# A change to a kernel

A Trainium2 kernel in raw Bass. Each change is traced through the code before it is run; then its result is given, and at the end why.

## The inputs

From the reference program:

~~~python
D_MODEL = 1024
BATCH = 1
SEQ = 256
DEPTH = 1
GRID_W = 64
CTX_LEN = 256
EPS = 1e-6
ROPE_THETA = 10000.0
Q_BLOCK = 128
DIFF_HEADS = 4
DIFF_HEAD_DIM = 64
DIFF_V_DIM = 2 * DIFF_HEAD_DIM
DIFF_WIDTH = DIFF_HEADS * DIFF_V_DIM
DIFF_SCALE = DIFF_HEAD_DIM ** -0.5
MLA_HEADS = 4
MLA_NOPE = 128
MLA_ROPE = 64
MLA_V = 128
MLA_Q_RANK = 256
MLA_KV_RANK = 128
MLA_WIDTH = MLA_HEADS * MLA_V
MLA_SCALE = (MLA_NOPE + MLA_ROPE) ** -0.5
MIX_WIDTH = DIFF_WIDTH + MLA_WIDTH
ROPE_PAIRS = DIFF_HEAD_DIM // 4
IN_SPLITS = (DIFF_HEADS * 2 * DIFF_HEAD_DIM,
             DIFF_HEADS * 2 * DIFF_HEAD_DIM,
             DIFF_HEADS * DIFF_V_DIM,
             MLA_Q_RANK,
             MLA_KV_RANK,
             MLA_ROPE)
IN_COLS = sum(IN_SPLITS)
N_EXPERTS = 32
TOP_K = 4
D_FF = 1024
SWIGLU_LIMIT = 7.0
SWIGLU_ALPHA = 1.702
MOE_BLOCK = 128
POOL_WINDOWS = (2, 4, 8, 16)
POOL_GROUP = D_MODEL // 8
POOL_WIDTH = len(POOL_WINDOWS) * POOL_GROUP
DIL_HEADS_PER_GROUP = 4
S5_CH = 16
def setup_inputs(seed=0):
    out = dict(first_inputs(seed))
    for name, value in second_inputs(seed + 1).items():
        if name != "x":
            out[name + "_2"] = value
    return out
def setup_inputs(seed=0):
    import zlib
    import numpy as np
    out = dict(_drawn_inputs(seed))
    spreads = {}
    factors = {'attn_norm_w': 3.099,
     'q_norm_w': 8.0,
     'kv_norm_w': 8.0,
     'lambda_q1': 3.338,
     'lambda_q2': 200.0,
     'lambda_k2': 3.135,
     'subln_w': 3.532,
     'router_b': 10.663,
     'b1': 8.0,
     'b2': 8.0,
     'attn_norm_g_2': 4.152,
     'pool_scale_2': 6.681,
     's5_a_re_2': 64.0,
     's5_a_im_2': 31.4,
     's5_log_dt_2': 33.096,
     's5_b_re_2': 43.752,
     's5_b_im_2': 44.896,
     's5_c_re_2': 44.16,
     's5_c_im_2': 43.416,
     'ffn_norm_g_2': 13.331,
     'final_norm_g_2': 22.829,
     'rel_bias_2': 3.505}
    for name, (base, spread) in spreads.items():
        noise = np.random.default_rng([zlib.crc32(name.encode()), seed]).standard_normal(out[name].shape)
        drawn = base * np.exp(spread * noise) if base else spread * noise
        out[name] = jnp.asarray(drawn.astype(out[name].dtype))
    for name, factor in factors.items():
        out[name] = (out[name] * factor).astype(out[name].dtype)
    return out
~~~

## The kernel

This version passes the check below. Parts that the changes do not touch are left out, as marked.

~~~python
from contextlib import ExitStack
import concourse.bass as bass
from concourse import mybir
ALU = mybir.AluOpType
ACT = mybir.ActivationFunctionType
F32 = mybir.dt.float32
AX_X = mybir.AxisListType.X
EPS = 1e-6
NS = 8
NX = 7
N1 = 4
SLOT = 2048
WHOLE = [(0, 1), (2, 3), (4, 5), (6, 7), (NS + 6, NS + 5), (NS + 4, NS + 3), (NS + 2, NS + 1), (NS + NX, NS + NX + 1), (NS + NX + 2, NS + NX + 3)]
NE = 32
S = 128
BIG = 1.0e30
PAR = {}
CST = {}
def _table(into, rows):
    at = 0
    for name, n in rows:
        into[name] = (at, at + n)
        at += n
    return at
PAR_N = _table(PAR, [("c2", 16), ("b_ada", 48), ("attn_w", 8), ("qn_w", 2), ("kvn_w", 1), ("sub_w", 1),
                     ("ffn_w", 8), ("fin_w", 8), ("attn2_w", 8), ("ffn2_w", 8), ("fin2_w", 8), ("lam", 4),
                     ("b1", 512), ("pscale", 4), ("s5_are", 16), ("s5_aim", 16), ("s5_ldt", 16), ("s5_d", 4)])
CST_N = _table(CST, [("ident", 128), ("ones", 128), ("rot", 128), ("cos", 256), ("sin", 256), ("m01", 384), ("mneg", 384), ("inv", 1024),
                     ("tri", 128), ("before", 128), ("iota", 2 * S), ("eps", 1)])
class Waits:
    def __init__(self, eng):
        self.eng, self.seen = eng, {}
    def copy(self):
        one = Waits(self.eng)
        one.seen = dict(self.seen)
        return one
    def wait_ge(self, sem, value):
        if value > self.seen.get(id(sem), 0):
            self.eng.wait_ge(sem, value)
            self.seen[id(sem)] = value
class Order:
    def __init__(self, waits, sem):
        self.waits, self.sem, self.n = waits, sem, 0
    def count(self, ins):
        ins.then_inc(self.sem, 1)
        self.n += 1
        return self.n
    def wait(self):
        self.waits.wait_ge(self.sem, self.n)
class Group:
    def __init__(self, bank, n, room, use):
        self.bank, self.n, self.room, self.use = bank, n, room, use
class Load:
    def __init__(self, slot, fill, after, src, m, n, rank=None, added=0, part=None):
        self.added, self.part, self.slots = added, part, None
        self.slot, self.fill, self.after, self.src, self.m, self.n, self.rank = slot, fill, after, src, m, n, rank
class Plan:
    def __init__(self, slots):
        self.n, self.uses, self.groups, self.parts, self.ticks, self.ups = 0, [0] * 8, {}, {}, {}, {}
        self.slots, self.turn, self.fills, self.spent_at = list(slots), 0, {}, {}
        self.added_at = {}
        self.loads, self.weights, self.open, self.homes, self.held = [], {}, {}, [], []
    def rotate(self, banks):
        self.banks, self.at = list(banks), -1
    def next_bank(self):
        self.at += 1
        return self.banks[self.at % len(self.banks)]
    def group(self, key, bank=None, moved=True, parts=1):
        bank = self.next_bank() if bank is None else bank
        self.n += parts
        room = self.uses[bank]
        self.uses[bank] += 1 if moved else 0
        self.groups[key] = Group(bank, self.n, room, self.uses[bank])
        return bank
    def part(self, key, parts):
        self.n += parts
        self.parts[key] = self.n
    def tick(self, name, key):
        self.ups[name] = self.ups.get(name, 0) + 1
        self.ticks[name, key] = self.ups[name]
    def load(self, src, m, n, rank=None, slot=None):
        if slot is None:
            slot = self.slots[self.turn % len(self.slots)]
            self.turn += 1
        self.fills[slot] = self.fills.get(slot, 0) + 1
        self.loads.append(Load(slot, self.fills[slot], self.spent_at.get(slot, 0), src, m, n, rank, self.added_at.pop(slot, 0)))
        return self.loads[-1]
    def weight(self, key, src, n, per=4, homes=None):
        k = src.shape[0] // 128
        self.weights[key] = (per, [self.load(src[a * 128:(a + min(per, k - a)) * 128, :], min(per, k - a), n, None, homes and homes[a // per]) for a in range(0, k, per)])
    def home(self):
        self.turn += 1
        return self.homes[(self.turn - 1) % len(self.homes)]
    def part_load(self, home, src, rank, part):
        slots = home if part is None else home[part:part + 1]
        first = slots[0]
        self.fills[first] = self.fills.get(first, 0) + 1
        after = max(self.spent_at.get(i, 0) for i in slots)
        self.loads.append(Load(first, self.fills[first], after, src, len(slots), SLOT, rank, 0, part))
        self.loads[-1].slots = slots
        return self.loads[-1]
    def blocks(self, keys, srcs, ranks, homes, halves=False):
        if halves:
            made = [[self.part_load(h, src, rank, part) for h, src, rank in zip(homes, srcs, ranks)] for part in range(2)]
            for key, *loads in zip(keys, *made):
                self.weights[key] = (2, loads)
        else:
            for key, src, rank, h in zip(keys, srcs, ranks, homes):
                parts = [None] if h in WHOLE else [0, 1]
                self.weights[key] = (2, [self.part_load(h, src, rank, part) for part in parts])
    def used(self, key, part):
        for one in self.weights[key][1]:
            if one.part == part or (one.part is None and part == 1):
                for i in one.slots:
                    self.spent_at[i] = self.n
    def rejoin(self, fresh):
        k = self.turn % len(self.homes)
        old = self.homes[k:] + self.homes[:k]
        self.homes, self.turn, self.held = old[:len(old) - fresh] + self.held + old[len(old) - fresh:], 0, []
    def spent(self, key):
        for one in self.weights[key][1]:
            self.spent_at[one.slot] = self.n
def build(nc, I, out):
    ctx = ExitStack()
    with ctx:
        def sb(name, n):
            return ctx.enter_context(nc.sbuf_tensor(name, [128, n], F32))
        def sem(name):
            return ctx.enter_context(nc.semaphore(name))
        ring = sb("ring", NS * SLOT)
# ... lines 131 to 134 left out
        most = ctx.enter_context(nc.sbuf_tensor("most", [128, 2], mybir.dt.int32))
        ids = ctx.enter_context(nc.sbuf_tensor("ids", [128, 32], mybir.dt.int32))
        AR = 30280
        TOP = AR - 2048
        arena = sb("arena", AR)
        PS = ctx.enter_context(nc.psum_tensor("PS", [128, 4096], F32))
        tabs = nc.dram_tensor("phase_scratch", [4, 2, 128, 1024], F32, kind="Internal").ap()
        skew_row = nc.dram_tensor("skew_row", [12, 384], F32, kind="Internal").ap()
        skew = nc.dram_tensor("skew_scratch", [12, 128, 384], F32, kind="Internal").ap()
        def C(name):
            a, b = CST[name]
            return cst[:, a:b]
        def Pm(name, i=None):
            a, b = PAR[name]
            return par[:, a:b] if i is None else par[:, a + i:a + i + 1]
        at = [0, 0]
        def take(*dims):
            n = 1
            for d in dims:
                n *= d
            a = at[0]
            at[0] += n
            assert at[0] <= AR, at[0]
            v = arena[:, a:a + n]
            if len(dims) == 2:
                v = v.rearrange("p (a b) -> p a b", a=dims[0])
            return v
        def sm(n=1):
            a = at[1]
            at[1] += n
            assert at[1] <= 480
            return small[:, a:a + n]
        def slot_view(i, n=1):
            if i < NS:
                return ring[:, i * SLOT:(i + n) * SLOT]
            i -= NS
            if i == NX + N1:
                return cst[:, CST["cos"][0]:CST["cos"][0] + SLOT]
            if i >= NX:
                return arena[:, once[0] + (i - NX) * SLOT:once[0] + (i - NX + n) * SLOT]
            return arena[:, TOP - (i + 1) * SLOT:TOP - (i + 1 - n) * SLOT]
# ... lines 176 to 181 left out
        pe_done = sem("pe_done")
        moved = [sem(f"bank_moved{i}") for i in range(8)]
        slot_in = {}
# ... lines 185 to 198 left out
        plan = Plan(range(NS))
        plan.rotate(range(8))
        G, T, RMS = plan.groups, plan.ticks, {}
        def psum(key, a=0, b=512):
            g = G[key].bank * 512
            return PS[:, g + a:g + b]
        def rms_plan(key, K, n, bank=None):
            q = plan.ups.get("sq", 0)
            plan.ups["sq"] = q + K
            RMS[key] = (q, K, n)
            plan.group(("rms", key), bank, parts=0)
            plan.tick("rb", key)
        wrs, brow = take(8, 32), take(32)
        KEPT_TOP = at[0]
# ... lines 213 to 252 left out
        PRE = [("silu",)] + [("phase", i) for i in range(8)] + [("power", k) for k in range(7)] + [("b1t", q) for q in range(4)] + [("rms", "x")]
        PRE += [("mrow", 0, k) for k in range(8)] + [("mcol", 0), ("aw",), ("h", 0), ("ctxsquare",)]
        late = []
        BESIDE = {("dk", j): [("add", j)] for j in range(4)}
        BESIDE.update({("cq", 0): [("add", 4)], ("ckv",): [("add", 5)], ("kr", 0): [("add", 6), ("add", 7)], ("dv", 1): [("mrow", 1, 7)], ("dv", 2): [("mcol", 1)]})
        FETCH = {("dq", 3): [(0, 0), (1, 1)], ("add", 1): [(2, 1)], ("add", 2): [(3, 1)], ("add", 3): [(4, 1), (5, 2)], ("add", 4): [(6, 1)], ("add", 5): [(7, 2)]}
        ADA = {}
        def dense(s, roped=False):
            PRE.append(s)
            PRE.extend(late)
            PRE.extend(BESIDE.get(s, []))
            late[:] = [("rope",) + s] if roped else []
# ... lines 265 to 281 left out
        UNITS = [(h, t) for h in range(8) for t in range(2)]
        AHEAD = 3
# ... lines 284 to 325 left out
        ROPE_FROM = {"dq": (128, 0, 256), "dk": (128, 256, 512), "kr": (64, 256, 512), "qr": (64, 0, 256)}
        ROTS_PRE = {"score": [0, 1, 2, 3], "turn": [4], "value": [5], "mcol": [6]}
        pre_turns = {k: -1 for k in ROTS_PRE}
        ROPES, PBUF = [s[1:] for s in PRE if s[0] == "rope"], []
        SOFTS = [s[1:] for s in PRE if s[0] == "soft"]
        def from_pre(name):
            pre_turns[name] += 1
            return ROTS_PRE[name][pre_turns[name] % len(ROTS_PRE[name])]
# ... lines 334 to 412 left out
        TURNS = [s for s in PRE if s[0] == "turn"]
        rope_to = {"dq": dq, "dk": dk, "qr": qr}
        def rope_into(name, j):
            return kr if name == "kr" else rope_to[name][:, j, :]
        def rms_source(key, k):
            if key == "x" or key == "ffn":
                return xv[:, k, :]
            if key == "ctx":
                return ctxT[:, k, :]
            if key == "cq":
                return cq[:, k, :]
            return ckv
        def rms_into(key):
            if key == "x":
                return rbs[:, 0, :]
            if key == "ctx":
                return rbs[:, 1, :]
            return rq if key == "cq" else rk
        SCALE = {"dq": 0.125, "qn": 192 ** -0.5, "qr": 192 ** -0.5}
        RMS_D = {"x": 1024, "ctx": 1024, "cq": 256, "ckv": 128}
        def tensor_pre(pe, w):
            def tile(key, k, a, b):
                per, mine = plan.weights[key]
                one = mine[k // per]
                w.wait_ge(slot_in[one.slot], 16 * one.fill)
                v = slot_view(one.slot)[:, 0:one.m * one.n].rearrange("p (k n) -> p k n", k=one.m)
                return v[:, k % per, a:b]
            def room(g):
                w.wait_ge(moved[g.bank], g.room)
# ... lines 442 to 633 left out
        def pool_pre(pool, w, own):
# ... lines 635 to 651 left out
                    def by(v):
                        return v[:, q * 4:q * 4 + 4].unsqueeze(2).to_broadcast([128, 4, n])
# ... lines 654 to 673 left out
            w.wait_ge(row_out, 16)
            pool.dma_start(skew, skew_row.unsqueeze(1).to_broadcast([12, 128, 384])).then_inc(skew_out, 16)
        def scalar_pre(act, w):
            act.dma_start(par[:, :], I["par"]).then_inc(par_in, 16)
# ... lines 678 to 680 left out
            for s in PRE:
# ... lines 682 to 710 left out
                elif kind == "mrow" and s[2] == 7:
                    m = s[1]
                    g = G["mrow", m]
                    if m == 0:
                        late = plan.weights["w_ada", 0][1][5]
                        w.wait_ge(slot_in[late.slot], 16 * late.fill)
                        act.dma_start(cst[:, 256:e0], I["cst"][:, 256:e0]).then_inc(cst_in, 16)
                    w.wait_ge(pe_done, g.n)
# ... lines 719 to 817 left out
        def vector_pre(dve, w, own):
            dt, th, kk, wc, wsn, lbr, lbi, dn, t1, t2, t3, t4, t5 = phase_t
            are, aim = Pm("s5_are"), Pm("s5_aim")
            for s in PRE:
# ... lines 822 to 831 left out
                elif kind == "phase":
# ... lines 833 to 841 left out
                    elif s[1] == 2:
# ... lines 843 to 845 left out
                        own.wait()
                        dve.tensor_scalar(th, th, 3.1415925, -3.1415925, ALU.min, ALU.max).then_inc(ph_dve, 1)
                    elif s[1] == 3:
                        w.wait_ge(ph_act, 4)
# ... lines 850 to 893 left out
                elif kind == "add":
                    k = s[1]
                    one = ADA[k]
                    sum_of = slot_view(ADA[0].slot)
                    w.wait_ge(slot_in[one.slot], 16 * one.fill)
                    if k:
                        w.wait_ge(row_added, T["added", k] - 1)
                        dve.scalar_tensor_tensor(out=sum_of, in0=slot_view(one.slot), scalar=c2p[:, k, 0:1], in1=sum_of, op0=ALU.mult, op1=ALU.add).then_inc(row_added, 1)
                    else:
                        w.wait_ge(c2_ready, 1)
# ... lines 904 to 919 left out
                elif kind == "h":
# ... lines 921 to 923 left out
                    for k in range(8):
                        dve.scalar_tensor_tensor(out=hT[:, k, t0:t0 + 256], in0=src[:, k, :], scalar=aw[:, k, v:v + 1], in1=rbs[:, v, :], op0=ALU.mult, op1=ALU.mult).then_inc(h_scaled, 1)
                elif kind == "rope":
                    name, j = s[1:]
# ... lines 928 to 1013 left out
                elif kind == "fold":
# ... lines 1015 to 1020 left out
                    w.wait_ge(wr_in, 32)
                    dve.tensor_tensor(wrs, wr, fw.unsqueeze(2).to_broadcast([128, 8, 32]), ALU.mult).then_inc(wrs_ready, 1)
                elif kind == "weave":
                    w.wait_ge(pe_done, g.n)
# ... lines 1025 to 1046 left out
        tokc, keycol, ccol, ecol, kcol, rank, mxf = sm(2), sm(), sm(), sm(), sm(), sm(), sm()
# ... lines 1048 to 1062 left out
        plan.homes = [(4, 5), (6, 7)] + [(NS + i, NS + i - 1) for i in (6, 4, 2)] + [(NS, NS + NX + N1)]
        plan.held = [(0, 1), (2, 3)]
        plan.turn = 0
# ... lines 1066 to 1073 left out
        MAIN_UNITS = [(0, 2, 0, 64), (5, 2, 0, 64), (20, 4, 0, 32), (2, 1, 0, 128), (7, 2, 0, 64), (24, 4, 0, 32), (3, 1, 0, 128),
                      (9, 2, 0, 64), (28, 4, 0, 32), (4, 1, 0, 128), (11, 2, 0, 64), (13, 2, 0, 64), (15, 2, 0, 64), (17, 3, 0, 32)]
        MORE_UNITS = [(r, 1, 128 if 2 <= r < 5 else 64, 128) for r in range(17)] + [(r, 2, 192, 64) for r in (0, 5)]
        MORE_UNITS += [(17, 3, 32, 32)] + [(r, 4, 32, 32) for r in (20, 24, 28)]
        FIXED = 2
        BANKS = (0, 2, 1, 3)
        def expert_steps(lo, hi, sort):
            last = hi - 1
            yield ("pick", lo)
            if lo == 0 and sort[8]:
                yield ("count",)
            yield ("gather", lo)
            if lo == 0 and sort[8]:
                yield ("ids",)
            for i in range(lo, hi):
                for k in range(8):
                    if i == lo and k == 7 and i < last:
                        yield ("gather", i + 1)
                        yield ("gates", i + 1)
                    yield ("up", i, k)
                    if k == 1 and i > lo:
                        yield ("flip", i - 1)
                    if i == lo:
                        yield from sort[k]
                        if k == 2:
                            yield ("gates", lo)
                            yield ("pick", lo + 1)
                if i > lo:
                    yield ("down", i - 1)
                if lo < i < last:
                    yield ("gather", i + 1)
                    yield ("gates", i + 1)
                if i == lo + 1 and sort[8]:
                    yield ("b2",)
                if i > lo:
                    yield ("scatter", i - 1)
                if i + 2 <= last:
                    yield ("pick", i + 2)
            yield ("flip", last)
            if sort[8]:
                yield ("early",)
            yield ("down", last)
            yield ("scatter", last)
        PLAIN = {k: [] for k in range(9)}
        SORT = dict(PLAIN)
        SORT[0], SORT[1], SORT[8] = [("softmax",)], [("permute",)], [("b2",)]
        LAST = len(MAIN_UNITS) - 1
        def plan_experts(x, p, steps):
            p.rotate(range(4, 8))
            for s in steps:
                kind = s[0]
                i = s[1] if len(s) > 1 else 0
                r0, lanes, first, width = x.units[i]
                fixed = x.first and i == 0
                if kind == "pick":
                    p.tick("pick", i)
                elif kind == "gather":
                    for c in range(2):
                        p.group(("gx", i, c))
                elif kind == "gates":
                    p.group(s)
                    p.tick("gates", i)
                elif kind == "up":
                    k = s[2]
                    if k % 2 == 0:
                        at = slice(k * 128, k * 128 + 256)
# ... lines 1140 to 1151 left out
                elif kind == "down":
                    for k in range(0, 8, 2):
                        if k % 4 == 0 and not (fixed and k == 0):
                            at = slice(k * 128, k * 128 + 512)
                            keys = [("w2", i, k // 4, n) for n in range(lanes)]
# ... lines 1157 to 1173 left out
                elif kind == "b2":
                    for c in range(4):
                        p.group(("b2", c))
                elif kind in ("count", "ids"):
                    p.group(s)
                elif kind == "softmax":
                    p.group(("posT",))
                    p.group(("gT",))
                elif kind == "permute":
                    p.group(("permute",))
        class Experts:
            def __init__(self, units, of_plan, first, tag):
                self.units, self.plan, self.first = units, of_plan, first
                self.picked, self.spread = sem("picked" + tag), sem("spread" + tag)
                self.gate_sig, self.acted = sem("gate_sig" + tag), sem("acted" + tag)
        EXPERTS = Experts(MAIN_UNITS, plan, True, "")
        MAIN_STEPS = list(expert_steps(0, len(MAIN_UNITS), SORT))
        plan_experts(EXPERTS, plan, MAIN_STEPS)
        MAIN_N, MAIN_USES, MAIN_LOADS = plan.n, list(plan.uses), len(plan.loads)
        dve_own_more = sem("dve_own_more")
        more = Plan([])
        more.homes = WHOLE[:7] + [(NS, NS + NX + N1)]
        MORE = Experts(MORE_UNITS, more, False, "_more")
        MORE_STEPS = list(expert_steps(0, len(MORE_UNITS), PLAIN))
        plan_experts(MORE, more, MORE_STEPS)
        MORE.pe_done, MORE.moved, MORE.slot_in = sem("pe_done_more"), [sem(f"bank_moved_more{i}") for i in range(8)], {i: sem(f"slot_in_more{i}") for i in sorted({one.slot for one in more.loads})}
        EXPERTS.pe_done, EXPERTS.moved, EXPERTS.slot_in = pe_done, moved, slot_in
        def tensor_route(pe, w):
            def room(g):
                w.wait_ge(moved[g.bank], g.room)
            for t in range(2):
                for c in range(2):
                    g = G["hm", t, c]
                    room(g)
                    for j in range(4):
# ... lines 1209 to 1218 left out
        def tensor_experts(pe, w, x, steps):
            g_of = x.plan.groups
            def bank(key, a=0, b=512):
                o = g_of[key].bank * 512
                return PS[:, o + a:o + b]
            def room(g):
                w.wait_ge(x.moved[g.bank], g.room)
            def arrived(key, part):
                loads = x.plan.weights[key][1]
                one = loads[part] if len(loads) == 2 else loads[0]
                w.wait_ge(x.slot_in[one.slot], 16 * one.fill)
                a = part * SLOT if one.part is None else 0
                return slot_view(one.slot, one.m)[:, a:a + SLOT]
            for s in steps:
                kind = s[0]
# ... lines 1234 to 1269 left out
                            m = pe.matmul(bank(("up", i, b))[rows[n], :], xs[:, k, rows[n]], tiles[n][:, b * 512:(b + 1) * 512], start=k == 0, stop=False, skip_group_check=True)
# ... lines 1271 to 1325 left out
                elif kind == "count":
# ... lines 1327 to 1331 left out
                    m.then_inc(pe_done, 1)
                elif kind == "ids":
                    w.wait_ge(perm_ready, 1)
                    room(g_of["ids",])
                    pe.matmul(bank(("ids",), 0, 32)[0:1, :], ecol[0:32, :], perm[0:32, :], start=True, stop=True, skip_group_check=True)
                    pe.matmul(bank(("ids",), 32, 64)[0:1, :], ccol[0:32, :], perm[0:32, :], start=True, stop=True, skip_group_check=True).then_inc(pe_done, 1)
                elif kind == "softmax":
                    g = g_of["posT",]
# ... lines 1340 to 1359 left out
        def scalar_route(act, w):
            g = G["route",]
            w.wait_ge(pe_done, g.n)
            act.activation(r2, psum(("route",), 64, 66), ACT.Sqrt, scale=1.0 / 1024, bias=eps).then_inc(route_root, 1)
            w.wait_ge(route_root, 2)
            w.wait_ge(moved[G["weave",].bank], G["weave",].use)
            for t in range(2):
                for c in range(2):
                    g = G["hm", t, c]
                    w.wait_ge(pe_done, g.n)
                    act.activation(hm[t][:, c * 512:(c + 1) * 512], psum(("hm", t, c)), ACT.Copy, scale=r2[:, t:t + 1]).then_inc(moved[g.bank], 1)
        def scalar_experts(act, w, own, x, steps):
            g_of = x.plan.groups
            def bank(key, a=0, b=512):
                o = g_of[key].bank * 512
                return PS[:, o + a:o + b]
            for s in steps:
                kind = s[0]
                if kind == "gather":
                    i = s[1]
                    for c in range(2):
                        g = g_of["gx", i, c]
                        w.wait_ge(x.pe_done, g.n)
                        if i:
                            w.wait_ge(x.pe_done, x.plan.parts["up", i - 1, 7])
                        for j in range(4):
                            k = 4 * c + j
                            m = act.activation(xs[:, k, :], bank(("gx", i, c), j * S, (j + 1) * S), ACT.Identity, scale=fwp[:, k:k + 1], bias=fwp[:, 8 + k:9 + k])
                        m.then_inc(x.moved[g.bank], 1)
                elif kind == "count":
                    for t in range(2):
                        w.wait_ge(route_dve, t + 1)
                        act.activation(lgs[t][:, 0:32], lgs[t][:, 0:32], ACT.Exp, bias=nms[t]).then_inc(route_act, 1)
                elif kind == "up" and s[2] == 7:
# ... lines 1394 to 1402 left out
                elif kind == "down":
                    i = s[1]
                    g = g_of["down", i, 1]
                    if not x.first or i < LAST:
                        w.wait_ge(x.pe_done, g.n)
                        act.activation(ysr[:, 512:1024], bank(("down", i, 1)), ACT.Copy).then_inc(x.moved[g.bank], 1)
# ... lines 1409 to 1422 left out
        def vector_route(dve, w, own):
# ... lines 1424 to 1441 left out
            last = [0, 0]
            def after(t):
                w.wait_ge(own.sem, last[t])
            for t in range(2):
# ... lines 1446 to 1483 left out
        def vector_experts(dve, w, own, x, steps):
            g_of = x.plan.groups
            def bank(key, a=0, b=512):
                o = g_of[key].bank * 512
                return PS[:, o + a:o + b]
            for s in steps:
# ... lines 1490 to 1523 left out
                elif kind == "up" and s[2] == 7:
                    i = s[1]
                    for c in range(2):
                        if i:
                            w.wait_ge(x.gate_sig, 2 * i - 1 + c)
                        w.wait_ge(x.pe_done, g_of["up", i, c].n)
                        dve.tensor_scalar(gm[c], bank(("up", i, c)), 7.0, None, ALU.min).then_inc(x.moved[c], 1)
                        w.wait_ge(x.pe_done, g_of["up", i, 2 + c].n)
                        dve.tensor_scalar(um[c], bank(("up", i, 2 + c)), 7.0, -7.0, ALU.min, ALU.max).then_inc(x.moved[2 + c], 1)
                    for c in range(2):
                        w.wait_ge(x.moved[2 + c], g_of["up", i, 2 + c].use)
# ... lines 1535 to 1575 left out
                elif kind == "count":
# ... lines 1577 to 1584 left out
                    own.wait()
                    own.count(dve.tensor_reduce(rank[0:32, :], kcmp[0:32, :], AX_X, ALU.add))
                    own.wait()
                    dve.tensor_scalar(perm[0:32, :], C("iota")[0:32, 0:32], rank[0:32, :], None, ALU.is_equal).then_inc(perm_ready, 1)
                elif kind == "ids":
                    g = g_of["ids",]
                    w.wait_ge(pe_done, g.n)
                    dve.tensor_copy(ids[0:1, :], bank(("ids",), 0, 32)[0:1, :]).then_inc(ids_ready, 1)
                    dve.tensor_tensor(room_row[0:1, :], bank(("ids",), 32, 64)[0:1, :], room_row[0:1, :], ALU.add).then_inc(moved[g.bank], 1)
                    w.wait_ge(moved[g.bank], g.use)
                    own.count(dve.tensor_reduce(mxf[0:1, :], room_row[0:1, :], AX_X, ALU.max))
# ... lines 1596 to 1608 left out
                    g = g_of["posT",]
                    w.wait_ge(pe_done, g.n)
                    own.count(dve.tensor_copy(pT[0:32, :], bank(("posT",), 256, 512)[0:32, :]))
                    own.wait()
                    dve.scalar_tensor_tensor(out=pT[0:32, :], in0=bank(("posT",), 0, 256)[0:32, :], scalar=1.0, in1=pT[0:32, :], op0=ALU.add, op1=ALU.mult).then_inc(moved[g.bank], 1)
                    w.wait_ge(moved[g.bank], g.use)
                    g = g_of["gT",]
                    w.wait_ge(pe_done, g.n)
                    dve.tensor_copy(gT[0:32, :], bank(("gT",), 0, 256)[0:32, :]).then_inc(moved[g.bank], 1)
                elif kind == "permute":
                    g = g_of["permute",]
                    w.wait_ge(pe_done, g.n)
                    own.count(dve.tensor_copy(posS, bank(("permute",), 0, 64).rearrange("p (a b) -> p a b", a=2)))
                    dve.tensor_copy(gS, bank(("permute",), 64, 128).rearrange("p (a b) -> p a b", a=2)).then_inc(moved[g.bank], 1)
                    w.wait_ge(moved[g.bank], g.use)
        def load_all(sp, w, loads, done, filled):
            known = {}
            for one in loads:
                if one.slots is None:
                    v = slot_view(one.slot)[:, 0:one.m * one.n].rearrange("p (k n) -> p k n", k=one.m)
                    w.wait_ge(row_added, one.added)
                    w.wait_ge(done, one.after)
                    sp.dma_start(v, one.src.rearrange("(k p) n -> p k n", p=128)).then_inc(filled[one.slot], 16)
                    continue
                src, a = one.src, (one.part or 0) * SLOT
                if one.rank is not None:
                    if one.rank not in known:
                        w.wait_ge(ids_ready, 1)
                        known[one.rank] = sp.value_load(ids[0:1, one.rank:one.rank + 1], min_val=0, max_val=NE - 1)
                    src = src[bass.ds(known[one.rank], 1), :, :]
                w.wait_ge(done, one.after)
                rows = src.rearrange("e (p j) n -> p e (j n)", p=128)[:, :, a:a + one.m * SLOT]
                sp.dma_start(slot_view(one.slot, one.m).unsqueeze(1), rows).then_inc(filled[one.slot], 16)
        def all_done(w, x):
            w.wait_ge(x.pe_done, x.plan.n)
        def first_done(w):
            w.wait_ge(pe_done, MAIN_N)
            for b in range(8):
                w.wait_ge(moved[b], MAIN_USES[b])
        def experts_done(w):
            w.wait_ge(pe_done, MAIN_N)
            for b in range(8):
                w.wait_ge(moved[b], MAIN_USES[b])
        by_use = sorted(range(NS), key=lambda i: plan.spent_at[i])
        plan.slots, gate_slots, plan.turn = by_use[0:6], by_use[6:], 0
        at[0] = 0
        rows2 = take(2, 256)
        xn = take(8, 256)
# ... lines 1657 to 1669 left out
        gs = [take(256) for _ in range(3)]
        gst = [slot_view(i).rearrange("p (k t) -> p k t", k=8) for i in gate_slots]
        ct = scr[:, 0:1024].rearrange("p (a b) -> p a b", a=2)
        ctmp = scr[:, 1024:1536]
# ... lines 1674 to 1699 left out
        POST = []
        def projT_steps(name, c0, tiles):
            for j in range(0, tiles, 2):
                yield [("projT", name, c0, tiles, j)]
        def projV_steps(name, c0, n):
            for j in range(0, n, 512):
                for t in range(2):
                    yield [("projV", name, c0, n, j, t)]
        def gate_steps(bi):
            for f in range(8):
                yield [("gate", bi, f)]
# ... lines 1711 to 1737 left out
        def recurrence_steps():
            yield [("s5init",), ("bias_of", 0), ("bias_of", 1)]
            left = []
            for q in range(4):
                for hp in range(2):
                    yield left + [("s5body", q, hp)]
                    left = [("s5out", q, hp)]
                left.append(("s5y", q))
            yield left + [("gelu",)]
        def put(it):
            POST.extend(next(it, []))
# ... lines 1749 to 1751 left out
        for one in projT_steps("sq", 2816, 4):
            POST += one
        put(rec)
        for one in projT_steps("sk", 3328, 4):
# ... lines 1756 to 1758 left out
        for n, one in enumerate(projV_steps("sv", 3840, 512)):
# ... lines 1760 to 1762 left out
        for n, one in enumerate(filler_steps()):
# ... lines 1764 to 1769 left out
        for one in att:
# ... lines 1771 to 1778 left out
        KEPT = {0: (2, 768, 4), 1: (1, 512, 2)}
        BRANCH = {0: (0, 4), 3: (1280, 4)}
        PARTS = [(0, 3)], [(0, 2), (2, 3)]
        ROTS = {"f": [0, 1], "a": [2, 3, 4], "b": [5, 6], "o": [7]}
        turn_of = {k: -1 for k in ROTS}
        def from_rot(name):
            turn_of[name] += 1
            return ROTS[name][turn_of[name] % len(ROTS[name])]
        def norm_plan(key):
            q = plan.ups["sq"]
            plan.ups["sq"] = q + 8
            RMS[key] = (q, 8, 256)
            plan.group(("rms", key), plan.next_bank(), parts=0)
            plan.tick("rb", key)
# ... lines 1793 to 1902 left out
        plan.slots = oldest[0:2] + gate_slots + oldest[2:]
        plan.turn = 0
# ... lines 1905 to 1942 left out
        AT_WIDE, AT_TURNED = list(wide_of), list(turned_of)
        BRANCHES = [s for s in POST if s[0] == "branch"]
        DILS = [s[1:3] for s in POST if s[0] == "dil" and s[-1] == 0]
        def proj_dest(name):
            return {"us": us, "sq": sbq, "sk": sbk, "lq": dlq, "lk": dlk, "pu": pu, "sv": sbv, "lv": dlv}[name]
        def s5_key(q, hp):
            return 2 * q + hp + 1
        def tensor_post(pe, w):
            def tile(key, k, a, b):
                per, mine = plan.weights[key]
                one = mine[k // per]
                w.wait_ge(slot_in[one.slot], 16 * one.fill)
                v = slot_view(one.slot)[:, 0:one.m * one.n].rearrange("p (k n) -> p k n", k=one.m)
                return v[:, k % per, a:b]
            def room(g):
                w.wait_ge(moved[g.bank], g.room)
            def normed(k):
                one = G["factor",]
                if k < 7:
                    w.wait_ge(norm_done, k + 1)
                else:
                    w.wait_ge(moved[one.bank], one.use)
            def x2_sum(f):
                if f == 0:
                    room(G["x2norm",])
                w.wait_ge(x2_square, f + 1)
                for t in range(2):
                    i = pe.matmul(psum(("x2norm",), t, t + 1), sqf[f % 4][:, t * 128:(t + 1) * 128], ones[:, 0:1], start=f == 0 and t == 0, stop=f == 7, skip_group_check=True)
                i.then_inc(pe_done, 1)
            def norm_sums(key, tiles):
                q = RMS[key][0]
                room(G["rms", key])
                for k in range(8):
                    w.wait_ge(sq_ready, q + k + 1)
                    pe.matmul(psum(("rms", key), 0, 256), ones, tiles[k % 2][:, 0:256], start=k == 0, stop=k == 7, skip_group_check=True).then_inc(sq_spent, 1)
            for s in POST:
# ... lines 1979 to 2042 left out
                elif kind == "kept":
                    _, i_, f = s
                    K = KEPT[i_][2]
# ... lines 2046 to 2164 left out
            def up(f, k, half):
                src, key = (hw if f < 2 else hn), ("wg2", "wu2")[half]
                if f == 0:
                    w.wait_ge(hw_ready, k + 1)
                elif f == 2:
                    w.wait_ge(hn_ready, k + 1)
                a = f % 4 * 128
                return pe.matmul(psum(("ff", f), half * 256, half * 256 + 256), tile((key, f // 4), k, a, a + 128), src[:, k, :], start=k == 0, stop=k == 7, skip_group_check=True)
# ... lines 2173 to 2214 left out
            def norm_squares(key, tiles, to):
                q, g = RMS[key][0], G["rms", key]
                for k in range(8):
                    if k >= 2:
                        w.wait_ge(sq_spent, q + k - 1)
                    act.activation(tiles[k % 2][:, 0:256], xv[:, k, :], ACT.Square).then_inc(sq_ready, 1)
                w.wait_ge(sq_spent, q + 8)
                act.activation(to, psum(("rms", key), 0, 256), ACT.Sqrt, scale=1.0 / 1024, bias=eps).then_inc(moved[g.bank], 1)
# ... lines 2223 to 2353 left out
        def vector_post(dve, w, own):
            merged = Order(w, mg_ready)
            def norm_apply(key, to, wname, r):
                g = G["rms", key]
                w.wait_ge(moved[g.bank], g.use)
                own.count(dve.reciprocal(r, r))
                own.wait()
                for k in range(8):
                    i = dve.scalar_tensor_tensor(out=to[:, k, :], in0=xv[:, k, :], scalar=Pm(wname, k), in1=r, op0=ALU.mult, op1=ALU.mult)
                i.then_inc(norm_done, 1)
# ... lines 2364 to 2482 left out
                    def b32(v):
                        return v.unsqueeze(2).to_broadcast([128, 16, 32])
                    def v32(v):
                        return v.rearrange("p (a b) -> p a b", b=32)
# ... lines 2487 to 2556 left out
            def factor(n, key):
                g = G[key]
                w.wait_ge(moved[g.bank], g.use)
                w.wait_ge(post_root, n + 1)
                dve.reciprocal(ff_r[n], ff_r[n]).then_inc(ff_root, 1)
                w.wait_ge(ff_root, 4 * n + 1)
                if n:
                    w.wait_ge(pe_done, G["x2factor",].n)
                dve.tensor_scalar(ffd[0], ident, ff_r[n][:, 0:1], None, ALU.mult).then_inc(ff_root, 1)
                dve.tensor_scalar(ffd[1], ident, ff_r[n][:, 1:2], None, ALU.mult).then_inc(ff_root, 2)
            def add_pair(i):
                w.wait_ge(out_square, i + 1)
                dve.tensor_tensor(sqf[i][:, 0:256], sqf[i][:, 0:256], sqf[i][:, 256:512], ALU.add).then_inc(out_pair, 1)
            factor(0, ("x2norm",))
            for f in range(22):
                key = ("ff", f)
                g, sg = G[key], gsf[f % 3]
                if f < 2:
                    one = G["x2factor",]
                    w.wait_ge(moved[one.bank], one.use)
                    w.wait_ge(pe_done, g.n)
                    dve.tensor_tensor(fft[f].rearrange("p (a b) -> p a b", a=2), psum(key).rearrange("p (a b) -> p a b", a=2), rff.unsqueeze(1).to_broadcast([128, 2, 256]), ALU.mult).then_inc(moved[g.bank], 1)
                    if f == 0:
                        w.wait_ge(hw_ready, 8)
# ... lines 2581 to 2684 left out
        def vector(dve):
# ... lines 2686 to 2690 left out
            w.wait_ge(most_ready, 1)
            with dve.If(dve.value_load(most[0:1, 0:1], min_val=0, max_val=512) > S):
                inside = Waits(dve)
                first_done(inside)
                mine = Order(inside, dve_own_more)
                mine.count(dve.memset(yacc, 0.0))
                mine.wait()
                vector_experts(dve, inside, mine, MORE, MORE_STEPS)
                all_done(inside, MORE)
                for b in range(4, 8):
# ... lines 2701 to 2706 left out
        def scalar(act):
# ... lines 2708 to 2712 left out
            w.wait_ge(most_ready, 1)
            with act.If(act.value_load(most[0:1, 0:1], min_val=0, max_val=512) > S):
                inside = Waits(act)
                first_done(inside)
# ... lines 2717 to 2721 left out
        def gpsimd(pool):
            w = Waits(pool)
            own = Order(w, pool_own)
            pool_pre(pool, w, own)
            w.wait_ge(most_ready, 1)
            with pool.If(pool.value_load(most[0:1, 0:1], min_val=0, max_val=512) > S):
                inside = Waits(pool)
                all_done(inside, MORE)
                inside.wait_ge(more_added, 8)
            pool_post(pool, w, own)
        @block.sync
        def sync(sp):
            w = Waits(sp)
            sp.dma_start(xv, I["xT"].rearrange("(k p) t -> p k t", p=128)).then_inc(x_in, 16)
            load_all(sp, w, plan.loads[:10], pe_done, slot_in)
            sp.dma_start(ctxT, I["ctxT"].rearrange("(k p) t -> p k t", p=128)).then_inc(ctx_in, 16)
            load_all(sp, w, plan.loads[10:MAIN_LOADS], pe_done, slot_in)
            w.wait_ge(most_ready, 1)
            with sp.If(sp.value_load(most[0:1, 0:1], min_val=0, max_val=512) > S):
                inside = Waits(sp)
                first_done(inside)
                load_all(sp, inside, more.loads, MORE.pe_done, MORE.slot_in)
                all_done(inside, MORE)
            load_all(sp, w, plan.loads[MAIN_LOADS:], pe_done, slot_in)
            to = out.rearrange("(k p) t -> p k t", p=128)
            for i, (mine, more_of) in enumerate(((2, 0), (4, 0), (5, 1), (5, 3))):
                w.wait_ge(out_ready, mine)
                if more_of:
                    w.wait_ge(out_more, more_of)
                sp.dma_start(to[:, 2 * i:2 * i + 2, :], xv[:, 2 * i:2 * i + 2, :]).then_inc(out_done, 16)
            w.wait_ge(out_done, 64)
_RAW = {"w_ada": (1024, 6144), "w_in": (1024, 1984), "w_uq": (256, 768), "w_ukv": (128, 1024), "w_out": (1024, 1024),
# ... lines 2754 to 2757 left out
_NAMES = {"rel_bias_2": "rel_bias", "pool_w_2": "pool_w", "s5_w_glu_2": "s5_w_glu", "w_branch_2": "w_branch",
          "w_gate_2": "w_gate", "w_up_2": "w_up", "w_down_2": "w_down"}
def constants():
    import numpy as np
    f = np.float32
    c = np.zeros((128, CST_N), f)
    def put(name, a):
        lo, hi = CST[name]
        c[:a.shape[0], lo:hi] = a
# ... lines 2767 to 2796 left out
    hot = np.zeros((33, 3, 384), f)
    for g, (win, dil) in enumerate(((128, 1), (512, 4), (2048, 16))):
        ok = (dist >= 0) & (dist % dil == 0) & (dist <= win)
        for n in range(384):
# ... lines 2801 to 2806 left out
def kernel(**inputs):
# ... lines 2808 to 2811 left out
    def col(a):
        return a.reshape(-1, 128).T
    p = _np.zeros((128, PAR_N), _np.float32)
    def put(name, a):
        lo, hi = PAR[name]
        p[:a.shape[0], lo:hi] = a
    put("c2", _np.stack([col(x["c"]), col(x["c_ctx"])], axis=2).reshape(128, 16))
    for name, src in (("b_ada", "b_ada"), ("attn_w", "attn_norm_w"), ("qn_w", "q_norm_w"), ("kvn_w", "kv_norm_w"),
                      ("sub_w", "subln_w"), ("ffn_w", "ffn_norm_w"), ("fin_w", "final_norm_w"),
                      ("attn2_w", "attn_norm_g_2"), ("ffn2_w", "ffn_norm_g_2"), ("fin2_w", "final_norm_g_2"),
                      ("b1", "b1"), ("pscale", "pool_scale_2"), ("s5_are", "s5_a_re_2"), ("s5_aim", "s5_a_im_2"),
                      ("s5_d", "s5_d_2")):
# ... lines 2824 to 2843 left out
    aps = {n: nc.dram_tensor("in_" + n, a.shape, F32, kind="ExternalInput").ap() for n, a in arrays.items()}
    out = nc.dram_tensor("out_0", (1024, 256), F32, kind="ExternalOutput").ap()
# ... lines 2846 to 2849 left out
~~~

## The check

Each version is built for the chip and then run in the instruction-level simulator with its race detector on. The run must end, and the outputs must be finite and agree with the reference within bounds. A version can fail by a data race, a semaphore race, a deadlock, NaN or inf, wrong values, a read of memory that it has not written, or a refusal by the build. The simulator fills memory that was never written with NaN and refuses most reads of bytes that still belong to an earlier tile.

## Change 1, to the kernel above

~~~diff
--- before.py
+++ after.py
@@ -60,6 +60,7 @@
         self.slots, self.turn, self.fills, self.spent_at = list(slots), 0, {}, {}
         self.added_at = {}
         self.loads, self.weights, self.open, self.homes, self.held = [], {}, {}, [], []
+        self.behind = {}
     def rotate(self, banks):
         self.banks, self.at = list(banks), -1
     def next_bank(self):
@@ -1121,6 +1122,7 @@
         def plan_experts(x, p, steps):
             p.rotate(range(4, 8))
             for s in steps:
+                p.behind[s] = p.n
                 kind = s[0]
                 i = s[1] if len(s) > 1 else 0
                 r0, lanes, first, width = x.units[i]
@@ -1190,6 +1192,7 @@
         MAIN_STEPS = list(expert_steps(0, len(MAIN_UNITS), SORT))
         plan_experts(EXPERTS, plan, MAIN_STEPS)
         MAIN_N, MAIN_USES, MAIN_LOADS = plan.n, list(plan.uses), len(plan.loads)
+        FIRST_RANKED = min(i for i, one in enumerate(plan.loads) if one.rank is not None)
         dve_own_more = sem("dve_own_more")
         more = Plan([])
         more.homes = WHOLE[:7] + [(NS, NS + NX + N1)]
@@ -1373,8 +1376,13 @@
             def bank(key, a=0, b=512):
                 o = g_of[key].bank * 512
                 return PS[:, o + a:o + b]
+            mine = plan.loads[FIRST_RANKED + 1:MAIN_LOADS:2] if x.first else []
+            known = {}
             for s in steps:
                 kind = s[0]
+                ready = [one for one in mine if one.after <= x.plan.behind[s]]
+                mine = mine[len(ready):]
+                load_all(act, w, ready, pe_done, slot_in, known)
                 if kind == "gather":
                     i = s[1]
                     for c in range(2):
@@ -1621,24 +1629,24 @@
                     own.count(dve.tensor_copy(posS, bank(("permute",), 0, 64).rearrange("p (a b) -> p a b", a=2)))
                     dve.tensor_copy(gS, bank(("permute",), 64, 128).rearrange("p (a b) -> p a b", a=2)).then_inc(moved[g.bank], 1)
                     w.wait_ge(moved[g.bank], g.use)
-        def load_all(sp, w, loads, done, filled):
-            known = {}
+        def load_all(queue, w, loads, done, filled, known=None):
+            known = {} if known is None else known
             for one in loads:
                 if one.slots is None:
                     v = slot_view(one.slot)[:, 0:one.m * one.n].rearrange("p (k n) -> p k n", k=one.m)
                     w.wait_ge(row_added, one.added)
                     w.wait_ge(done, one.after)
-                    sp.dma_start(v, one.src.rearrange("(k p) n -> p k n", p=128)).then_inc(filled[one.slot], 16)
+                    queue.dma_start(v, one.src.rearrange("(k p) n -> p k n", p=128)).then_inc(filled[one.slot], 16)
                     continue
                 src, a = one.src, (one.part or 0) * SLOT
                 if one.rank is not None:
                     if one.rank not in known:
                         w.wait_ge(ids_ready, 1)
-                        known[one.rank] = sp.value_load(ids[0:1, one.rank:one.rank + 1], min_val=0, max_val=NE - 1)
+                        known[one.rank] = queue.value_load(ids[0:1, one.rank:one.rank + 1], min_val=0, max_val=NE - 1)
                     src = src[bass.ds(known[one.rank], 1), :, :]
                 w.wait_ge(done, one.after)
                 rows = src.rearrange("e (p j) n -> p e (j n)", p=128)[:, :, a:a + one.m * SLOT]
-                sp.dma_start(slot_view(one.slot, one.m).unsqueeze(1), rows).then_inc(filled[one.slot], 16)
+                queue.dma_start(slot_view(one.slot, one.m).unsqueeze(1), rows).then_inc(filled[one.slot], 16)
         def all_done(w, x):
             w.wait_ge(x.pe_done, x.plan.n)
         def first_done(w):
@@ -2735,7 +2743,8 @@
             sp.dma_start(xv, I["xT"].rearrange("(k p) t -> p k t", p=128)).then_inc(x_in, 16)
             load_all(sp, w, plan.loads[:10], pe_done, slot_in)
             sp.dma_start(ctxT, I["ctxT"].rearrange("(k p) t -> p k t", p=128)).then_inc(ctx_in, 16)
-            load_all(sp, w, plan.loads[10:MAIN_LOADS], pe_done, slot_in)
+            load_all(sp, w, plan.loads[10:FIRST_RANKED], pe_done, slot_in)
+            load_all(sp, w, plan.loads[FIRST_RANKED:MAIN_LOADS:2], pe_done, slot_in)
             w.wait_ge(most_ready, 1)
             with sp.If(sp.value_load(most[0:1, 0:1], min_val=0, max_val=512) > S):
                 inside = Waits(sp)
~~~

### Trace

1. The hunks in order.
 - `Plan.behind = {}`: a new dictionary, with no device effect.
 - `p.behind[s] = p.n` at the head of each `plan_experts` step records the planned `pe_done` count before that step.
 - `FIRST_RANKED`: index of the first entry of `plan.loads` with a rank.
 - `scalar_experts`: `mine` is every second main load from `FIRST_RANKED + 1`. Before each step, `ready` is filtered out of it and issued on the scalar queue. This touches the ring, arena and cst slots, `slot_in`, `pe_done`, `ids_ready` and `ids`.
 - `load_all`: `sp` becomes `queue`, and `known` may be passed in.
 - `sync`: main loads are split into `[10:FIRST_RANKED]` and `[FIRST_RANKED:MAIN_LOADS:2]`.

2. Names and coverage. `FIRST_RANKED` and `MAIN_LOADS` are set before the engine closures run. `load_all` is defined after `scalar_experts`, but in the enclosing function before the closures are called. The slices `F, F+2, ...` and `F+1, F+3, ...` partition the range, so every load belongs to exactly one queue. For MORE, `mine` is empty, and `more.behind` is filled by its own `plan_experts` call. The step tuples yielded by `expert_steps` are distinct (`("b2",)` is yielded once, at `i == lo + 1`). This closes.

3. Legality. `act.dma_start` already loads `par` and `cst` in `scalar_pre`. The Trainium skill puts ACT and SP alike on hardware descriptor generation. `act.value_load` is already used on `most`. The value loaded from `ids` is bounded by `NE - 1`. Each rank new to this queue first executes `w.wait_ge(ids_ready, 1)`, which vector sets with `tensor_copy(ids[0:1, :], ...).then_inc(ids_ready, 1)`. So the new read has a writer and a wait. How many registers the scalar engine can hold for the ranks is not shown.

4. Can two queues confuse `slot_in`? Fill f+1 of a slot waits `done >= one.after`, set by `used` after the matmuls that themselves waited `slot_in >= 16 * f`. Whichever queue issues fill f+1, fill f has fully landed. The completion warning about two DMAs sharing a semaphore in flight therefore does not apply, provided each load is issued exactly once. That proviso is tested in step 7.

5. Can the scalar queue block itself at the start? If a ranked load of scalar's half satisfies `one.after <= behind` at `("pick", 0)`, scalar waits `ids_ready >= 1` before its own `("count",)` step. That step does `act.activation(lgs[t]... ACT.Exp ...).then_inc(route_act, 1)`. Does `ids` need it? PE needs `perm_ready`, set by vector at the end of its count step from `rank`. The count groups and gx groups use the rotation of banks 4 to 7: if count takes bank 4, gx takes 5 and 6 and ids takes 7, so no gx evacuation by scalar is needed for ids. The place where vector waits on `route_act` is left out in `vector_route` or `vector_experts`. The natural consumer is the later `softmax` step, but that is not printed. This stays a small open risk of a cycle.

6. Can a wait inside `load_all` exceed what PE can reach? `one.after <= behind[s]`, and `behind[s]` counts PE work planned before step s, for which scalar has already done its earlier steps. So this wait alone makes no cycle. A load whose `after` falls inside its own step would issue a step late. With 8 homes, a four-lane down takes at most 8 homes, all spent earlier, so that case looks absent there.

7. The removal of issued loads. `ready = [one for one in mine if one.after <= x.plan.behind[s]]` filters the whole remaining list, but `mine = mine[len(ready):]` removes a prefix. The two agree only if `ready` is a prefix, which holds if `after` never falls along the scalar list. Is that so?
 For a whole home, `used` sets both slots at part 1, so `after` is the count after the odd step. The home `(NS, NS + NX + N1)` is not in `WHOLE`, so the ordinary branch makes two loads. Its part 0 slot is spent at part 0, one step sooner, and its part 1 slot at part 1.
 Name the homes h0 to h7 with h7 this split one. With one lane the order is h6, h7p0, h7p1, with rising counts. With two lanes h6 carries n(k+1), h7p0 carries n(k), h7p1 carries n(k+1). The full list falls once, but alternation separates the neighbours: scalar gets h5 and h7p0 (h5 from an older pair), or h6 and h7p1. Neither falls.

8. Correction to the comfort of the two-lane case: `MAIN_UNITS` also has four-lane units (20, 24, 28) and a three-lane one (17). Take h4, h5, h6, h7 in one group and reloaded in order. The counts are n(k+1), n(k+1), n(k+1), n(k), n(k+1). If scalar's half holds h5 and h7p0, it sees n(k+1) then n(k). An eight-home round with the split home makes 9 loads, an odd number, so the half that holds h7p0 changes from round to round.
 The other branch, `halves`, lists all part 0 loads and then all part 1 loads. After two-lane groups loaded whole, four homes give h0p0 n1, h1p0 n1, h2p0 n3, h3p0 n3, h0p1 n1, h1p1 n1 and so on. Scalar's half is then n1, n3, n1, n3 on either parity. Which units pass `halves`, and where `rejoin` leaves the split home, is in left-out lines of `plan_experts`. Both shapes are printed possibilities, and one of them falls on any parity.

9. Following one fall, n1, n3, n1, n3 (loads A, B, C, D). At a step with `behind` at n1 but below n3, `ready` is [A, C]. Both are issued, then `mine[2:]` leaves [C, D]. B is never issued by anyone, because SP holds only the other half. At the next step C is ready again and is issued a second time into the same slot; its `done` wait is already seen.
 For B, PE later reaches `w.wait_ge(x.slot_in[one.slot], 16 * one.fill)`. No DMA supplies that count, so PE stalls, scalar and vector stall on `pe_done`, and SP stalls on a later `after`. For C, the second DMA writes the slot while the first may be in flight, and the extra 16 on `slot_in` could satisfy a later fill's wait early. The skill gives no order between two DMAs on one queue. The lost load is a certain hang; the doubled one is a possible race met earlier.

10. Scalar also runs `("b2",)`, `("early",)` and the last `("scatter", last)`. Loads planned for the last down have `after` from older homes, below the last recorded `behind`, so in a monotone list nothing would remain unissued. The post loads `plan.loads[MAIN_LOADS:]` stay on SP and wait on PE counts that cover scalar's fills.

11. Weighing. Names, operands, the `ids` read and cross-queue fills close. The route wait before `("count",)` is unproved but plausible. The prefix removal is sound only if `ready` is a prefix, as nondecreasing `after` ensures, and the split home and the half-block order both work against that with three or four lanes. The deciding home order is left out, so a pass remains quite possible. If it fails, a weight load is dropped and PE waits for ever, with a duplicate-DMA race as the runner-up. The forecast is a hang.

Verdict before the run: it deadlocks (chance of passing: 43 in 100).

### Result

The version failed with a data race.

~~~text
RaceCondition: Single-core race (core 0)
WRITE(arena) without proper synchronization with prior op WRITE(arena) that updates slot_in8 to 160, but this WRITE only waited on slot_in8 >= 144. Both are SDMA packets (numbered per (queue, engine) ring, over the whole run, in the order their producers registered them): prior is packets on HWDGE queue of Activation (qActDynamicHW) engines 0,1,2,3,4,5,6,7,8,9,10,11,12,13,14,15 (#44 on engine 0); current is packets on HWDGE queue of Activation (qActDynamicHW) engines 0,1,2,3,4,5,6,7,8,9,10,11,12,13,14,15 (#45 on engine 0): same ring (engine 0), but no packet from #44 up to (not including) #45  [cut]
Prior Instruction I-14416 : ACT DMACopy out=[dt.float32@arena_set+26184:[[30280, 128], [1, 2048]], R64[Activation_bcreg0_lo:Activation_bcreg0_hi]] in=[dt.float32@in_w1_set:R[Activation_tmp_14414][[4096, 128], [1, 2048]], R64[Activation_bcreg0_lo:Activation_bcreg0_hi]] queue=qActDynamicHW mode=Copy oob_is_err=True cce_op=AluOpType.bypass single_packet=False ant_dge_precooked=True  update:S[slot_in8]+=16
Current Instruction I-14417 : ACT DMACopy out=[dt.float32@arena_set+26184:[[30280, 128], [1, 2048]], R64[Activation_bcreg0_lo:Activation_bcreg0_hi]] in=[dt.float32@in_w1_set:R[Activation_tmp_14414][[4096, 128], [1, 2048]], R64[Activation_bcreg0_lo:Activation_bcreg0_hi]] queue=qActDynamicHW mode=Copy oob_is_err=True cce_op=AluOpType.bypass single_packet=False ant_dge_precooked=True  update:S[slot_in8]+=16
~~~

## Trying a fix

Steps 7 to 9 found it: the prefix removal reissues load C. I-14416 and I-14417 both write arena+26184, slot NS, through R[Activation_tmp_14414]; the second adds 16 to `slot_in8` at 160 after waiting for 144. The repair must drop exactly the issued loads. The message is cut.

~~~diff
--- before.py
+++ after.py
@@ -1382,5 +1382,5 @@
                 kind = s[0]
                 ready = [one for one in mine if one.after <= x.plan.behind[s]]
-                mine = mine[len(ready):]
+                mine = [one for one in mine if one.after > x.plan.behind[s]]
                 load_all(act, w, ready, pe_done, slot_in, known)
                 if kind == "gather":
~~~

The two filters now split the list, so no load is issued twice or dropped, and fills of one slot keep their order. A load is issued by the head of its planning step unless its `after` falls inside that step. Remaining risks are such a late load in a left-out down step, a last load with `after` beyond the final recorded count, and an ordering that the single SP list supplied silently. A pass is likely. Chance of passing: 80 in 100.

The patched version passed the check.

The pass confirms that keeping exactly the loads whose `after` exceeds `behind[s]` ends the double issue. It cures the fault and keeps both queues and the split list; the scalar half is still not issued in list order, since a load with a lower `after` may overtake, as the filter of change 1 already allowed. The double issue shows that this occurs: a load is selected again only if an unready load stood before it in `mine`. Which load that was, and where `after` falls, rests on left-out lines of `plan_experts`. The patched version was not run on a chip. "load C" is step 9's example label; in the message it is the load of I-14416 and I-14417, which have consecutive numbers, one destination and one source register.

## Why change 1 failed

Two DMA writes to the same bytes on one HWDGE queue need a completion wait between them: the message states it, and the Trainium skill also says that two DMAs on one queue are not ordered. Before the change, `load_all` walked one list on SP and issued each load once, and each later fill of a slot waited for the uses of the earlier one. A chip would be harmed: by the code, the dropped load leaves PE waiting on `slot_in` (not run).

The trace in hindsight. Steps 7 to 9 reached the cause, including the split home `(NS, NS + NX + N1)` whose part 0 is the slot in the message. Step 11 went wrong: it ranked the hang first, "with a duplicate-DMA race as the runner-up", although step 9 had called the race "met earlier". The second issue follows at a later step, with nothing making it wait for the first to land; a hang appears only once PE reaches the missing fill and all else has stopped. The printed `load_all`, whose only guard on a second issue is `w.wait_ge(done, one.after)`, already seen by `Waits`, shows that order before any run.

Step 6 counted "8 homes". `plan.homes` starts with six and `plan.held` keeps two until `rejoin`, so its bound and the "eight-home round" of step 8 do not hold before `rejoin`, whose call is left out. Step 5 left a cycle at `("count",)` open; the patched version passes, so none exists there. The dropped load, the second fault, is also gone from the patched version.

To carry over. When a work list is selected by a filter but shortened by `len(ready)`, check that the selected items must form a prefix; otherwise one DMA is issued twice and another never. Then rank the unordered duplicate DMA ahead of the hang, which shows only when a consumer reaches the missing fill.
